# A change to a kernel

A Trainium2 kernel in Tile for eight cores. Each change is traced through the code before it is run; then its result is given, and at the end why.

## The inputs

From the reference program:

~~~python
D_MODEL = 1024
BATCH = 1
SEQ = 512
DEPTH = 2
NORM_EPS = 1e-6
D_FF = 2816
FFN_RES_SCALE = 0.5
A_HEADS = 8
A_HEAD_DIM = 64
A_PATTERNS = ((128, 1), (512, 4), (2048, 16))
A_BLOCK = 128
B_HEADS = 4
B_HEAD_DIM = 128
B_CONV = 4
B_CHUNK = 64
C_D_INNER = 2 * D_MODEL
C_HEAD_DIM = 64
C_HEADS = C_D_INNER // C_HEAD_DIM
C_GROUPS = 4
C_STATE = 128
C_CONV = 4
C_CHUNK = 64
A_WIDTH = A_HEADS * A_HEAD_DIM
B_WIDTH = B_HEADS * B_HEAD_DIM
EVEN_IN = 3 * A_WIDTH + 4 * B_WIDTH + 2 * B_HEADS
C_XBC = C_D_INNER + 2 * C_GROUPS * C_STATE
ODD_IN = C_D_INNER + C_XBC + C_HEADS
N_EVEN = (DEPTH + 1) // 2
N_ODD = DEPTH // 2
kernel_name = 'hybrid_dilated_attn_gdn_mamba2_trunk'
_drawn_inputs = setup_float32
def setup_float32(seed: int = 0) -> dict:
    key = jax.random.key(0)
    ks = iter(jax.random.split(key, 24))
    def nrm(shape, scale):
        return scale * jax.random.normal(next(ks), shape, jnp.float32)
    x = nrm((BATCH, SEQ, D_MODEL), 1.0)
    norm_w = 1.0 + nrm((DEPTH, 6, D_MODEL), 0.05)
    ffn_w_gate = nrm((DEPTH, 2, D_MODEL, D_FF), D_MODEL ** -0.5)
    ffn_w_up = nrm((DEPTH, 2, D_MODEL, D_FF), D_MODEL ** -0.5)
    ffn_w_down = nrm((DEPTH, 2, D_FF, D_MODEL), D_FF ** -0.5)
    even_w_in = nrm((N_EVEN, D_MODEL, EVEN_IN), D_MODEL ** -0.5)
    even_conv_w = nrm((N_EVEN, B_CONV, 3 * B_WIDTH), B_CONV ** -0.5)
    even_a_log = jnp.log(jax.random.uniform(next(ks), (N_EVEN, B_HEADS), jnp.float32, 1.0, 16.0))
    even_dt_bias = _dt_bias(next(ks), (N_EVEN, B_HEADS))
    even_head_norm_w = 1.0 + nrm((N_EVEN, B_HEAD_DIM), 0.05)
    even_w_out = nrm((N_EVEN, A_WIDTH + B_WIDTH, D_MODEL), (A_WIDTH + B_WIDTH) ** -0.5)
    odd_w_in = nrm((N_ODD, D_MODEL, ODD_IN), D_MODEL ** -0.5)
    odd_conv_w = nrm((N_ODD, C_CONV, C_XBC), C_CONV ** -0.5)
    odd_conv_b = nrm((N_ODD, C_XBC), 0.02)
    odd_dt_bias = _dt_bias(next(ks), (N_ODD, C_HEADS))
    odd_a_log = jnp.log(jax.random.uniform(next(ks), (N_ODD, C_HEADS), jnp.float32, 1.0, 16.0))
    odd_d_skip = 1.0 + nrm((N_ODD, C_HEADS), 0.05)
    odd_out_norm_w = 1.0 + nrm((N_ODD, C_D_INNER), 0.05)
    odd_w_out = nrm((N_ODD, C_D_INNER, D_MODEL), C_D_INNER ** -0.5)
    return {'x': x, 'norm_w': norm_w, 'ffn_w_gate': ffn_w_gate, 'ffn_w_up': ffn_w_up,
            'ffn_w_down': ffn_w_down, 'even_w_in': even_w_in, 'even_conv_w': even_conv_w,
            'even_a_log': even_a_log, 'even_dt_bias': even_dt_bias, 'even_head_norm_w': even_head_norm_w,
            'even_w_out': even_w_out, 'odd_w_in': odd_w_in, 'odd_conv_w': odd_conv_w,
            'odd_conv_b': odd_conv_b, 'odd_dt_bias': odd_dt_bias, 'odd_a_log': odd_a_log,
            'odd_d_skip': odd_d_skip, 'odd_out_norm_w': odd_out_norm_w, 'odd_w_out': odd_w_out}
def setup_float32(seed=0):
    import zlib
    import numpy as np
    out = dict(_drawn_inputs(seed))
    spreads = {}
    factors = {'odd_conv_b': 4.005, 'odd_d_skip': 2.7}
    for name, (base, spread) in spreads.items():
        noise = np.random.default_rng([zlib.crc32(name.encode()), seed]).standard_normal(out[name].shape)
        drawn = base * np.exp(spread * noise) if base else spread * noise
        out[name] = jnp.asarray(drawn.astype(out[name].dtype))
    for name, factor in factors.items():
        out[name] = (out[name] * factor).astype(out[name].dtype)
    return out
def setup_inputs():
    return {k: jnp.asarray(v).astype(jnp.bfloat16) for k, v in setup_float32(0).items()}
~~~

## The kernel

This version passes the check below. Parts that the changes do not touch are left out, as marked.

~~~python
import numpy as np
import concourse.bass as bass
from concourse import mybir
from concourse.kernels.custom_comms.mesh import tile_mesh_einops_device
BF = mybir.dt.bfloat16
F32 = mybir.dt.float32
ALU = mybir.AluOpType
ACTF = mybir.ActivationFunctionType
G8 = [list(range(8))]
NB = 2
TB = 512 // NB
TO = TB // 8
NCH = TB // 128
EPS = 1e-6
LOFF = (0, 128, 384, 768)
ALL8 = ("core_a", "core_b", "hbm")
def input_shard_spec():
    return {
        "ffn_w_gate": (None, None, None, ALL8),
        "ffn_w_up": (None, None, None, ALL8),
        "ffn_w_down": (None, None, ALL8, None),
        "even_a_log": (None, ("core_a", "core_b")),
        "even_dt_bias": (None, ("core_a", "core_b")),
        "even_head_norm_w": (None, "hbm"),
        "odd_dt_bias": (None, ALL8),
        "odd_a_log": (None, ALL8),
        "odd_d_skip": (None, ALL8),
    }
# ... lines 29 to 46 left out
def kernel(tc, ins, outs):
# ... lines 48 to 51 left out
    with st:
        wp = st.enter_context(tc.sbuf_pool(name="wp", bufs=1))
        sb = st.enter_context(tc.sbuf_pool(name="sb", bufs=2))
        mx = st.enter_context(tc.sbuf_pool(name="mx", bufs=1))
        pm = st.enter_context(tc.psum_pool(name="pm", bufs=3))
# ... lines 57 to 59 left out
        V, S, T, P = nc.vector, nc.scalar, nc.tensor, nc.gpsimd
        S.preload_act_table_set("natural_log_exp_and_others")
        live, done, now = [], set(), [0.0]
        def spawn(g, t, prio):
            live.append([t, len(live), g, prio])
        def wait(key):
            while key not in done:
                yield 0.0, 0.2
        def pmt(shape, name="mm"):
            return pm.tile(shape, F32, name=name, tag="mm")
        smb = [psm.tile([128, 512], F32, name=f"smb{i}") for i in range(3)]
        trb = psm.tile([128, 1024], BF, name="trb")
        pfb = psm.tile([128, 512], F32, name="pfb")
        ring = {"sm": 0, "tr": 0}
        def view(t, off, shape):
            n = int(np.prod(shape[1:]))
            ap = t[0:shape[0], off:off + n]
            if len(shape) == 3:
                ap = ap.rearrange("p (a b) -> p a b", a=shape[1])
            return ap
        def pstt(shape):
            return smt(shape)
        def pft(shape, b):
            return view(pfb, b * 256, shape)
        def smt(shape):
            k = ring["sm"]
            ring["sm"] = (k + 1) % 6
            return view(smb[k // 2], (k % 2) * 256, shape)
        def ptt(shape):
            k = ring["tr"]
            ring["tr"] = 1 - k
            return view(trb, k * 512, shape)
        pid = nc.partition_id()
        gid = pid // 2
        xo = sb.tile([64, 1024], BF, name="xo", tag="lg")
# ... lines 95 to 98 left out
        ident_f = wp.tile([128, 128], F32, name="ident_f")
        nc.sync.dma_start(out=ident_f[:], in_=nc.inline_tensor(ident_n, name="c_ident")[:, :])
        rows1 = wp.tile([128, 128], BF, name="rows1")
        rows2 = wp.tile([32, 128], BF, name="rows2")
# ... lines 103 to 106 left out
        def alloc_ffn(f):
            g_t = wp.tile([128, 8, 352], BF, name=f"wg{f}", tag=f"wg{f % 2}")
            u_t = wp.tile([128, 8, 352], BF, name=f"wu{f}", tag=f"wu{f % 2}")
            d_t = wp.tile([128, 3, 1024], BF, name=f"wd{f}", tag=f"wd{f % 2}")
            wg.append(g_t)
            wu.append(u_t)
            wd.append(d_t)
        bulk = []
        def bl(dst, src):
            i = nc.sync.dma_start(out=dst, in_=src)
            if len(bulk) >= 3:
                tc.add_manual_dep(i.ins, bulk[-3].ins.name, mybir.DependencyInfo(mybir.DependencyClass.Sync, mybir.DependencyReason.DATA), reason="bulk load window")
            bulk.append(i)
        def load_ffn(f, pieces=4):
            alloc_ffn(f)
            l, k = f // 2, f % 2
            n = 8 // pieces
            for i in range(pieces):
                ks = slice(i * n * 128, (i + 1) * n * 128)
                bl(wg[f][:, i * n:(i + 1) * n, :], ins["ffn_w_gate"][l, k, ks, :].rearrange("(k p) n -> p k n", p=128))
                bl(wu[f][:, i * n:(i + 1) * n, :], ins["ffn_w_up"][l, k, ks, :].rearrange("(k p) n -> p k n", p=128))
            for i in range(2):
                bl(wd[f][:, i, :], ins["ffn_w_down"][l, k, i * 128:(i + 1) * 128, :])
            bl(wd[f][0:96, 2, :], ins["ffn_w_down"][l, k, 256:352, :])
        load_ffn(0, 4)
        wE = wp.tile([128, 8, 578], BF, name="wE")
        ewi = ins["even_w_in"]
        def load_cols(dst, src, c0, off, n):
            bl(dst[:, :, c0:c0 + n], src[0, :, bass.ds(off, n)].rearrange("(k p) n -> p k n", p=128))
# ... lines 136 to 144 left out
        hcol = wp.tile([128, 4], BF, name="hcol")
# ... lines 146 to 148 left out
        ocol = wp.tile([128, 10], BF, name="ocol")
# ... lines 150 to 163 left out
        triu = wp.tile([128, 128], F32, name="triu")
        neg = wp.tile([128, 128], F32, name="neg")
        levf = sb.tile([128, 7, 128], F32, name="levf", tag="snd")
        lev = wp.tile([128, 7, 128], BF, name="lev")
        logc = wp.tile([128, 1280], F32, name="logc")
# ... lines 169 to 172 left out
        woE = wp.tile([128, 8, 1024], BF, name="woE")
# ... lines 174 to 177 left out
        wO = wp.tile([128, 8, 772], BF, name="wO")
# ... lines 179 to 184 left out
        woA = wp.tile([128, 8, 1024], BF, name="woA")
        for r in range(8):
            bl(woA[:, r, :], ins["odd_w_out"][0, 0 + r * 128:0 + (r + 1) * 128, :])
        ident = wp.tile([128, 128], BF, name="ident")
        V.tensor_copy(ident[:], ident_f[:])
        ones = wp.tile([128, 128], BF, name="ones")
        V.memset(ones[:], 1.0)
        ones_f = wp.tile([128, 128], F32, name="ones_f")
        P.memset(ones_f[:], 1.0)
        eps = wp.tile([128, 1], F32, name="eps")
        V.memset(eps[:], EPS)
        one_c = wp.tile([128, 1], F32, name="one_c")
        V.memset(one_c[:], 1.0)
        cols = wp.tile([128, 128], F32, name="cols")
# ... lines 199 to 205 left out
        h = wp.tile([128, NB, 8, TO], F32, name="h")
# ... lines 207 to 211 left out
        def wb(idx):
            return cols[:, idx * 8:(idx + 1) * 8].unsqueeze(2).broadcast_to([128, 8, TO])
        def cb(t):
            return t[:].unsqueeze(1).broadcast_to([128, 8, TO])
        def rms_rs(sq):
            ps = pstt([128, TO])
            for c in range(8):
                T.matmul(ps[:], lhsT=ones[:], rhs=sq[:, c, :], start=c == 0, stop=c == 7)
            rs = sb.tile([128, TO], F32, name="rs")
            S.activation(rs[:], ps[:], ACTF.Ln, bias=eps[:], scale=1.0 / 1024)
            S.activation(rs[:], rs[:], ACTF.Exp, scale=-0.5)
            return rs
        def a2a(dst, src, b):
            tile_mesh_einops_device(tc, dst, src, rearrange="R P S F -> S P R F", replica_groups=G8, stream=f"s{b}")
        def ag(dst, src, b):
            tile_mesh_einops_device(tc, dst, src, repeat="R P F -> S P R F", replica_groups=G8, stream=f"s{b}")
        def pre(b, idx):
            hb = h[:, b, :, :]
            sq = sb.tile([128, 8, TO], BF, name="sq")
            S.activation(sq[:], hb, ACTF.Square)
            y = sb.tile([128, 8, TO], F32, name="ypre")
            V.tensor_mul(y[:], hb, wb(idx))
            yield 0.0, 0.45
            rs = rms_rs(sq)
            yield 0.2, 0.6
            xs = sb.tile([128, 8, TO], BF, name="xs")
            V.tensor_mul(xs[:], y[:], cb(rs))
            xT = sb.tile([128, 8, 8, TO], BF, name=f"xT{b}", bufs=1)
            ag(xT[:].rearrange("p r k t -> p r (k t)"), xs[:].rearrange("p k t -> p (k t)"), b)
            yield 0.0, 5.0
            return xT
        def post(b, f3, idx):
            sq = sb.tile([128, 8, TO], BF, name="sq")
            S.activation(sq[:], f3, ACTF.Square)
            y = sb.tile([128, 8, TO], F32, name="ypre")
            V.tensor_mul(y[:], f3, wb(idx))
            yield 0.0, 0.45
            rs = rms_rs(sq)
            yield 0.2, 0.6
            V.tensor_mul(y[:], y[:], cb(rs))
            V.tensor_add(h[:, b, :, :], h[:, b, :, :], y[:])
            yield 0.0, 0.9
        def proj(ps, w_t, c0, n, xT):
            for k in range(8):
                T.matmul(ps.rearrange("p (r t) -> p r t", r=8), lhsT=w_t[:, k, c0:c0 + n], rhs=xT[:, :, k, :], start=k == 0, stop=k == 7)
        def ffn(b, f, xT):
            hT = sb.tile([128, 3, TB], BF, name="hT")
            fin = None
            for m in range(3):
                n = 128 if m < 2 else 96
                pgu = pmt([128, 2, TB])
                proj(pgu[0:n, 0, :], wg[f], m * 128, n, xT)
                sg = sigm(pgu[0:n, 0, :], TB, 0, n)
                yield 1.05, 0.0
                proj(pgu[0:n, 1, :], wu[f], m * 128, n, xT)
                if fin:
                    fin()
                def fin(m=m, n=n, pgu=pgu, sg=sg):
                    V.tensor_mul(sg[0:n, :], pgu[0:n, 0, :], sg[0:n, :])
                    V.tensor_mul(hT[0:n, m, :], pgu[0:n, 1, :], sg[0:n, :])
                yield 1.05, 0.8 if m == 2 else 0.0
            fin()
            yield 0.0, 0.9
            snd = sb.tile([128, 2, 8, 4, TO], BF, name="snd")
            rec = sb.tile([128, 2, 8, 4 * TO], BF, name=f"rec{b}", bufs=1)
            for c2 in range(4):
                pd = pmt([128, 2, TB])
# ... lines 279 to 297 left out
        cols2 = wp.tile([128, 64], F32, name="cols2")
        hcf = wp.tile([128, 4], F32, name="hcf")
        ocf = wp.tile([128, 10], F32, name="ocf")
        dg = [wp.tile([128, 12, 128], BF, name="dgE")]
        def prep():
            V.tensor_copy(lev[:], levf[:])
            cps = ptt([128, 128])
            T.transpose(cps[:], rows1[:], ident[:])
            V.tensor_copy(cols2[:, 0:32], cps[:, 96:128])
            cps2 = ptt([128, 32])
            T.transpose(cps2[:], rows2[:], ident[0:32, 0:32])
            V.tensor_copy(cols2[:, 32:64], cps2[:])
            V.tensor_copy(hcf[64:128, 0:1], hcol[64:128, 0:1])
            V.tensor_copy(hcf[:, 1:2], hcol[:, 1:2])
            S.activation(hcf[:, 2:3], hcol[:, 2:3], ACTF.Exp)
            V.tensor_scalar(out=hcf[:, 2:3], in0=hcf[:, 2:3], scalar1=-1.0, scalar2=None, op0=ALU.mult)
            V.tensor_copy(ocf[:, 0:4], ocol[:, 0:4])
            V.tensor_copy(ocf[:, 8:10], ocol[:, 8:10])
            S.activation(ocf[:, 4:8], ocol[:, 4:8], ACTF.Exp)
            V.tensor_scalar(out=ocf[:, 4:8], in0=ocf[:, 4:8], scalar1=-1.0, scalar2=None, op0=ALU.mult)
            yield 0.2, 0.5
            for t in range(12):
                V.tensor_scalar(out=dg[0][:, t, :], in0=ident[:], scalar1=cols2[:, t:t + 1], scalar2=None, op0=ALU.mult)
                if t % 4 == 3:
                    yield 0.0, 1.0
            done.add("prep")
            yield from wait("attn1")
            dg.append(wp.tile([128, 16, 128], BF, name="dgO", tag="logc"))
            for t in range(16):
                V.tensor_scalar(out=dg[1][:, t, :], in0=ident[:], scalar1=cols2[:, 12 + t:13 + t], scalar2=None, op0=ALU.mult)
                yield 0.0, 1.0
            done.add("prep2")
        def sigm(src, n, p0=0, p1=128, bias=None, keep=False):
            xm = sb.tile([128, n], F32, name="sgx", bufs=3)
            if bias is None:
                V.tensor_scalar(out=xm[p0:p1], in0=src, scalar1=-40.0, scalar2=None, op0=ALU.max)
            else:
                V.tensor_scalar(out=xm[p0:p1], in0=src, scalar1=bias, scalar2=-40.0, op0=ALU.add, op1=ALU.max)
            if keep:
                e = sb.tile([128, n], F32, name="sge", bufs=2)
            else:
                e = xm
            S.activation(e[p0:p1], xm[p0:p1], ACTF.Exp, scale=-1.0)
            S.activation(e[p0:p1], e[p0:p1], ACTF.Ln, bias=one_c[p0:p1])
            sg = sb.tile([128, n], BF, name="sg", bufs=3)
            S.activation(sg[p0:p1], e[p0:p1], ACTF.Exp, scale=-1.0)
            return (sg, xm) if keep else sg
        def conv(ps, raw, d0, b, n=128, o=0):
            t0 = 3 + b * TB
            for s in range(4):
                T.matmul(ps, lhsT=dg[o][0:n, d0 + 3 - s, 0:n], rhs=raw[0:n, t0 - s:t0 - s + TB], start=s == 0, stop=s == 3)
        def softplus(dst, src, n):
            ab = sb.tile([128, n], F32, name="spab")
            S.activation(ab[:], src, ACTF.Abs)
            S.activation(ab[:], ab[:], ACTF.Exp, scale=-1.0)
            S.activation(ab[:], ab[:], ACTF.Ln, bias=one_c[:])
            V.scalar_tensor_tensor(out=dst, in0=src, scalar=0.0, in1=ab[:], op0=ALU.max, op1=ALU.add)
        qT = mx.tile([64, 512], BF, name="qT")
        kT = mx.tile([64, 512], BF, name="kT")
        va = mx.tile([128, 4, 64], BF, name="va")
        raws = [mx.tile([128, 515], BF, name=f"raw{i}", tag=f"raw{i}") for i in range(3)]
# ... lines 359 to 363 left out
        def attn(b):
            pays = state["pay"][b]
            for c in range(NCH):
                qt = b * NCH + c
                nk = (qt + 1) * 128
                pss2 = pmt([128, 512])
                T.matmul(pss2[:, 0:nk], lhsT=qT[:, qt * 128:(qt + 1) * 128], rhs=kT[:, 0:nk], start=True, stop=True)
                lg = sb.tile([128, 512], F32, name="lg")
                mxc = sb.tile([128, 3], F32, name="mxc")
                V.tensor_add(lg[:, 0:nk], pss2[:, 0:nk], logc[:, LOFF[qt]:LOFF[qt] + nk])
                V.tensor_reduce(out=mxc[:, 0:1], in_=lg[:, 0:nk], axis=mybir.AxisListType.X, op=ALU.max, negate=True)
                yield 0.1 + 0.06 * qt, 1.3 + 0.2 * qt
                pr = sb.tile([128, 512], BF, name="pr")
                S.activation(pr[:, 0:nk], lg[:, 0:nk], ACTF.Exp, bias=mxc[:, 0:1], accum_out=mxc[:, 1:2])
                yield 0.0, 0.9
                V.reciprocal(mxc[:, 2:3], mxc[:, 1:2])
                V.tensor_scalar(out=pr[:, 0:nk], in0=pr[:, 0:nk], scalar1=mxc[:, 2:3], scalar2=None, op0=ALU.mult)
                yield 0.0, 0.8
                ppt = ptt([128, 4, 128])
                for kk in range(qt + 1):
                    T.transpose(ppt[:, kk, :], pr[:, kk * 128:(kk + 1) * 128], ident[:])
                pT = sb.tile([128, 4, 128], BF, name="pT")
                S.copy(pT[:, 0:qt + 1, :], ppt[:, 0:qt + 1, :])
                yield 0.1 * (qt + 1), 0.9
                pao = smt([64, 128])
                for kk in range(qt + 1):
                    T.matmul(pao[:], lhsT=va[:, kk, :], rhs=pT[:, kk, :], start=kk == 0, stop=kk == qt)
                S.copy(pays[0:64, c * 4:(c + 1) * 4, 0, :], pao[:].rearrange("p (s t) -> p s t", s=4))
                yield 0.06 * (qt + 1), 0.5
            done.add(f"attn{b}")
        def even(b, xT):
            tb = slice(b * TB, (b + 1) * TB)
            yield from wait("prep")
            if b:
                yield from wait("raw0")
            for i in (1, 0):
                ps = pmt([128, TB])
                proj(ps[:], wE, 128 + 128 * i, 128, xT)
                (S.copy if i else V.tensor_copy)(raws[i][:, 3 + b * TB:3 + (b + 1) * TB], ps[:])
                yield 1.05, 0.0
            ps = pmt([128, TB])
            proj(ps[0:66, :], wE, 512, 66, xT)
            vag = sb.tile([66, TB], F32, name="vag", bufs=1)
            V.tensor_copy(vag[:], ps[0:66, :])
            yield 1.05, 0.0
            qk = sb.tile([128, 2, TB], BF, name="qk")
            psk = pmt([128, TB])
            conv(psk[:], raws[1], 4, b)
            sgk = sigm(psk[:], TB)
            yield 0.55, 0.0
            pv = smt([128, NCH, 66])
            for c in range(NCH):
                T.transpose(pv[:, c, :], vag[:, c * 128:(c + 1) * 128], ident_f[0:66, 0:66])
            gat = sb.tile([128, NCH, 2], F32, name="gat")
# ... lines 418 to 420 left out
            psq = pmt([128, TB])
            conv(psq[:], raws[0], 0, b)
            sgq = sigm(psq[:], TB)
            yield 0.55, 0.0
            V.tensor_mul(qk[:, 1, :], psk[:], sgk[:])
            sq2 = sb.tile([128, 2, TB], BF, name="sq2")
            V.tensor_mul(sq2[:, 1, :], qk[:, 1, :], qk[:, 1, :])
            ps = pmt([128, TB])
            proj(ps[:], wE, 384, 128, xT)
            S.copy(raws[2][0:64, 3 + b * TB:3 + (b + 1) * TB], ps[0:64, :])
            done.add(f"raw{b}")
            sz = sb.tile([128, TB], BF, name="sz")
            sgz = sigm(ps[64:128, :], TB, 64, 128)
            yield 1.05, 0.0
            V.tensor_mul(qk[:, 0, :], psq[:], sgq[:])
            V.tensor_mul(sq2[:, 0, :], qk[:, 0, :], qk[:, 0, :])
            V.tensor_mul(sz[64:128, :], ps[64:128, :], sgz[64:128, :])
            beta = sb.tile([128, NCH], F32, name="beta")
            V.tensor_scalar(out=beta[:], in0=gat[:, :, 0], scalar1=-40.0, scalar2=None, op0=ALU.max)
            S.activation(beta[:], beta[:], ACTF.Exp, scale=-1.0)
            S.activation(beta[:], beta[:], ACTF.Ln, bias=one_c[:])
            S.activation(beta[:], beta[:], ACTF.Exp, scale=-1.0)
            xa = sb.tile([128, NCH], F32, name="xa")
            V.tensor_scalar(out=xa[:], in0=gat[:, :, 1], scalar1=hcf[:, 1:2], scalar2=None, op0=ALU.add)
            gg = sb.tile([128, NCH], F32, name="gg")
            softplus(gg[:], xa[:], NCH)
            V.tensor_scalar(out=gg[:], in0=gg[:], scalar1=hcf[:, 2:3], scalar2=None, op0=ALU.mult)
            betab = sb.tile([128, NCH], BF, name="betab")
            V.tensor_copy(betab[:], beta[:])
            yield 0.0, 0.2
            ps = pmt([128, TB])
# ... lines 452 to 455 left out
            pn = pmt([128, 2, TB])
            for i in (1, 0):
                T.matmul(pn[:, i, :], lhsT=ones[:], rhs=sq2[:, i, :], start=True, stop=True)
            rn = sb.tile([128, 2, TB], BF, name="rn")
            S.activation(pn[:], pn[:], ACTF.Ln, bias=eps[:])
            S.activation(rn[:], pn[:], ACTF.Exp, scale=-0.5)
            yield 0.3, 0.0
            pay = sb.tile([128, 8, 2, TO], BF, name="payE")
            state["pay"][b] = pay
            spawn(attn(b), now[0] + 0.3, 2 * b + 1)
            ps = pmt([128, TB])
            conv(ps[0:64, :], raws[2], 8, b, 64)
            vT = sb.tile([64, TB], BF, name="vT")
            sg = sigm(ps[0:64, :], TB, 0, 64)
            yield 0.55, 0.0
            pc = smt([128, 2, NCH])
            T.matmul(pc[:, 0, :], lhsT=triu[:], rhs=gg[:], start=True, stop=True)
            T.matmul(pc[:, 1, :], lhsT=ones_f[:], rhs=gg[:], start=True, stop=True)
            prow = pmt([128, 2, NCH, 128])
            for c in range(NCH):
                T.matmul(prow[:, 0, c, :], lhsT=gg[:, c:c + 1].broadcast_to([128, 128]), rhs=triu[:], start=True, stop=True)
                T.matmul(prow[:, 1, c, :], lhsT=betab[:, c:c + 1].broadcast_to([128, 128]), rhs=ident[:], start=True, stop=True)
            gc = sb.tile([128, 2, NCH], F32, name="gc")
            V.tensor_copy(gc[:], pc[:])
            dm = sb.tile([128, NCH, 128], F32, name="dm")
            for c in range(NCH):
                V.scalar_tensor_tensor(out=dm[:, c, :], in0=prow[:, 0, c, :], scalar=gc[:, 0, c:c + 1], in1=neg[:], op0=ALU.subtract, op1=ALU.add)
            br = sb.tile([128, NCH, 128], BF, name="br")
            S.copy(br[:], prow[:, 1, :, :])
            dT = sb.tile([128, NCH, 128], BF, name="dT")
            S.activation(dT[:], dm[:], ACTF.Exp)
            qh = sb.tile([128, TB], BF, name="qh")
            kh = sb.tile([128, TB], BF, name="kh")
            V.tensor_mul(kh[:], qk[:, 1, :], rn[:, 1, :])
            yield 0.6, 1.0
            dTb = sb.tile([128, NCH, 128], BF, name="dTb")
            V.tensor_mul(dTb[:], dT[:], br[:])
            V.scalar_tensor_tensor(out=qh[:], in0=qk[:, 0, :], scalar=dks, in1=rn[:, 0, :], op0=ALU.mult, op1=ALU.mult)
            er = sb.tile([128, NCH, 128], BF, name="er")
            S.activation(er[:], prow[:, 0, :, :], ACTF.Exp)
            ex = sb.tile([128, 3, NCH], F32, name="ex")
            S.activation(ex[:, 0:2, :], gc[:], ACTF.Exp)
            Xs, lTs, pgs = [], [], []
            for c in range(NCH):
# ... lines 500 to 502 left out
                aT = sb.tile([128, 128], BF, name="aT")
                V.tensor_mul(aT[:], pg[:, 0, :], dTb[:, c, :])
                lT = sb.tile([128, 7, 128], BF, name=f"lT{b}{c}", bufs=1)
                V.tensor_mul(lT[:], aT[:].unsqueeze(1).broadcast_to([128, 7, 128]), lev[:])
                X = sb.tile([128, 2, 128], BF, name=f"X{b}{c}")
# ... lines 508 to 514 left out
            qd = sb.tile([128, TB], BF, name="qd")
            beg = sb.tile([128, NCH], F32, name="beg")
            def side():
                V.tensor_mul(vT[:], pst_v[0:64, :], sg[0:64, :])
                dl = sb.tile([128, NCH], F32, name="dl")
                V.tensor_sub(dl[:], gc[:, 1, :], gc[:, 0, :])
                S.activation(ex[:, 2, :], dl[:], ACTF.Exp)
                V.tensor_mul(beg[:], beta[:], ex[:, 0, :])
                yield
                for c in range(NCH):
                    cs = slice(c * 128, (c + 1) * 128)
                    pt = ptt([128, 192])
                    T.transpose(pt[:, 0:128], kh[:, cs], ident[:])
                    T.transpose(pt[:, 128:192], vT[:, cs], ident[0:64, 0:64])
                    kb = sb.tile([128, 128], BF, name="kb", bufs=4)
                    kd = sb.tile([128, 128], BF, name="kd", bufs=4)
                    bv = sb.tile([128, 64], BF, name="bv", bufs=4)
                    S.activation(kb[:], pt[:, 0:128], ACTF.Copy, scale=beg[:, c:c + 1])
                    S.activation(kd[:], pt[:, 0:128], ACTF.Copy, scale=ex[:, 2, c:c + 1])
                    V.tensor_scalar(out=bv[:], in0=pt[:, 128:192], scalar1=beta[:, c:c + 1], scalar2=None, op0=ALU.mult)
                    kbs.append(kb)
                    kds.append(kd)
                    bvs.append(bv)
                    yield
                    pq = smt([128, 128])
                    T.matmul(pq[:], lhsT=kh[:, cs], rhs=qh[:, cs], start=True, stop=True)
                    qkT = sb.tile([128, 128], BF, name="qkT", bufs=4)
                    V.tensor_mul(qkT[:], pq[:], dT[:, c, :])
                    qkTs.append(qkT)
                    yield
                V.tensor_mul(qd[:], qh[:], er[:].rearrange("p c t -> p (c t)"))
            pst_v = ps
            sd = side()
            for l in range(1, 7):
                pzs, Zs = [], []
                for c in range(NCH):
                    pz = smt([128, 128])
                    T.matmul(pz[:], lhsT=lTs[c][:, l, :], rhs=Xs[c][:, 0, :], start=True, stop=True)
                    Z = sb.tile([128, 128], BF, name=f"Z{c}")
# ... lines 554 to 556 left out
                for c in range(NCH):
                    X, Z = Xs[c], Zs[c]
                    px = smt([128, 2, 128])
                    X2 = sb.tile([128, 2, 128], BF, name=f"X{b}{c}")
# ... lines 561 to 571 left out
            if b:
                yield from wait("gdn0")
            for c in range(NCH):
                cs = slice(c * 128, (c + 1) * 128)
                ss8 = slice(c * 4, (c + 1) * 4)
                TT = Xs[c][:, 1, :]
# ... lines 578 to 580 left out
                wT = sb.tile([128, 128], BF, name="wT")
# ... lines 582 to 587 left out
                vn = sb.tile([128, 64], BF, name="vn")
# ... lines 589 to 591 left out
                if b * NCH + c < 3:
                    pS = smt([128, 64])
                    T.matmul(pS[:], lhsT=kds[c][:], rhs=vn[:], start=True, stop=True)
                    Sn = sb.tile([128, 64], BF, name="Sst", bufs=3)
# ... lines 596 to 604 left out
                osq = sb.tile([128, 128], BF, name="osq")
# ... lines 606 to 613 left out
                yield 0.06, 0.3
            yield from wait(f"attn{b}")
            rec = sb.tile([128, 8, 2, TO], BF, name="recE")
            a2a(rec[:].rearrange("p r a t -> p r (a t)"), pay[:].rearrange("p r a t -> p r (a t)"), b)
            yield 0.0, 3.5
            ss = sb.tile([128, 4, TO], F32, name="ss4")
# ... lines 620 to 623 left out
            of = sb.tile([128, 8, TO], BF, name="ofE")
# ... lines 625 to 637 left out
        def odd(b, xT):
            if not oraw:
                for i in range(4):
                    oraw.append(mx.tile([128, 515], BF, name=f"oraw{i}", tag=f"raw{i}"))
                    V.memset(oraw[i][:, 0:3], 0.0)
            yield from wait("prep2")
            if b:
                yield from wait("oraw0")
            sz = sb.tile([128, 2, TB], BF, name="osz")
            xc = sb.tile([128, 4, TB], BF, name="xc", tag=f"lT{b}0", bufs=1)
            pend = []
            def flush(k):
                while len(pend) > k:
                    pend.pop(0)()
            def cv(i):
                ps = pmt([128, TB])
                conv(ps[:], oraw[i], 4 * i, b, o=1)
                sg, xb = sigm(ps[:], TB, bias=cols2[:, 32 + i:33 + i], keep=True)
                pend.append(lambda: V.tensor_mul(xc[:, i, :], xb[:], sg[:]))
            def raw(i):
                ps = pmt([128, TB])
                proj(ps[:], wO, 256 + 128 * i, 128, xT)
                (S.copy if i % 2 else V.tensor_copy)(oraw[i][:, 3 + b * TB:3 + (b + 1) * TB], ps[:])
            def zz(i):
                ps = pmt([128, TB])
                proj(ps[:], wO, 128 * i, 128, xT)
                sg = sigm(ps[:], TB)
                pend.append(lambda: V.tensor_mul(sz[:, i, :], ps[:], sg[:]))
            ps = pmt([128, TB])
            proj(ps[0:4, :], wO, 768, 4, xT)
            dtr = sb.tile([4, TB], F32, name="dtr", bufs=1)
            V.tensor_copy(dtr[:], ps[0:4, :])
            yield 1.05, 0.0
            raw(2)
            yield 1.05, 0.0
            pv = smt([128, NCH, 4])
            for c in range(NCH):
                T.transpose(pv[:, c, :], dtr[:, c * 128:(c + 1) * 128], ident_f[0:4, 0:4])
            xa = sb.tile([128, NCH, 4], F32, name="oxa")
            V.tensor_add(xa[:], pv[:], ocf[:, 0:4].unsqueeze(1).broadcast_to([128, NCH, 4]))
            raw(3)
            yield 1.1, 0.0
            cv(2)
            yield 0.55, 0.0
            raw(0)
            yield 1.05, 0.0
            cv(3)
            flush(1)
            yield 0.55, 0.0
            raw(1)
            done.add(f"oraw{b}")
            yield 1.05, 0.0
            cv(0)
# ... lines 691 to 693 left out
            dt = sb.tile([128, n4], F32, name="odt")
            softplus(dt[:], xa[:].rearrange("p c h -> p (c h)"), n4)
            aa = sb.tile([128, n4], F32, name="oaa")
# ... lines 697 to 700 left out
            ac = sb.tile([128, 2, n4], F32, name="oac")
            V.tensor_copy(ac[:], pc[:])
            eal = sb.tile([128, n4], F32, name="eal")
            S.activation(eal[:], ac[:, 1, :], ACTF.Exp)
            ed = sb.tile([128, n4], F32, name="oed")
            V.tensor_sub(ed[:], ac[:, 1, :], ac[:, 0, :])
            S.activation(ed[:], ed[:], ACTF.Exp)
            cv(1)
            flush(1)
            yield 0.9, 0.0
            pay = sb.tile([128, 8, 2, TO], BF, name="payO", tag="payE")
            pres = []
            for c in range(NCH):
                cs = slice(c * 128, (c + 1) * 128)
                h4 = slice(c * 4, c * 4 + 4)
                prow = pmt([128, 4, 128])
                for hd in range(4):
                    T.matmul(prow[:, hd, :], lhsT=aa[:, c * 4 + hd:c * 4 + hd + 1].broadcast_to([128, 128]), rhs=triu[:], start=True, stop=True)
                dm = sb.tile([128, 4, 128], F32, name="odm", tag="lg")
                for hd in range(4):
                    V.scalar_tensor_tensor(out=dm[:, hd, :], in0=prow[:, hd, :], scalar=ac[:, 0, c * 4 + hd:c * 4 + hd + 1], in1=neg[:], op0=ALU.subtract, op1=ALU.add)
                er = sb.tile([128, 4, 128], BF, name="oer", tag="dm")
                S.activation(er[:], prow[:], ACTF.Exp)
                E = sb.tile([128, 4, 128], BF, name="oE", tag="rn")
                S.activation(E[:], dm[:], ACTF.Exp)
                yield 0.9, 0.0
                zz(c)
# ... lines 728 to 734 left out
                xdt = sb.tile([128, 4, 64], BF, name="xdt", tag="qh")
                V.tensor_mul(xdt[:], pt[:, 0:256].rearrange("p (h d) -> p h d", h=4), dt[:, h4].unsqueeze(2).broadcast_to([128, 4, 64]))
                xde = sb.tile([128, 4, 64], BF, name="xde", tag="kh")
                V.tensor_mul(xde[:], xdt[:], ed[:, h4].unsqueeze(2).broadcast_to([128, 4, 64]))
                Bt = sb.tile([128, 128], BF, name="Bt")
                S.copy(Bt[:], pt[:, 256:384])
                M = sb.tile([128, 4, 128], BF, name="oM", tag="sq2")
                V.tensor_mul(M[:], pcb[:].unsqueeze(1).broadcast_to([128, 4, 128]), E[:])
                Cd = sb.tile([128, 4, 128], BF, name="oCd", tag="qk")
                V.tensor_mul(Cd[:], xc[:, 3, cs].unsqueeze(1).broadcast_to([128, 4, 128]), er[:])
                pres.append((xdt, xde, Bt, M, Cd))
                yield 0.35, 0.0
            flush(0)
            if b:
                yield from wait("ssd0")
            for c in range(NCH):
                cs = slice(c * 128, (c + 1) * 128)
# ... lines 752 to 754 left out
                if b * NCH + c < 3:
                    pS = smt([128, 4, 64])
                    T.matmul(pS[:].rearrange("p h d -> p (h d)"), lhsT=Bt[:], rhs=xde[:].rearrange("p h d -> p (h d)"), start=True, stop=True)
                    Sn = sb.tile([128, 4, 64], BF, name="oS", tag="qd", bufs=2)
                    if Sp is None:
                        V.tensor_copy(Sn[:], pS[:])
                    else:
                        tmp = sb.tile([128, 4, 64], F32, name="oSt", tag="vag", bufs=1)
                        V.tensor_mul(tmp[:], Sp[:], eal[:, h4].unsqueeze(2).broadcast_to([128, 4, 64]))
                        V.tensor_add(Sn[:], tmp[:], pS[:])
                    ostate["S"] = Sn
                py = smt([128, 2, 128])
# ... lines 767 to 773 left out
                for j in range(2):
                    yt = sb.tile([128, 128], BF, name="oyt", tag="vT")
# ... lines 776 to 778 left out
            rec = sb.tile([128, 8, 2, TO], BF, name="recO", tag="recE")
# ... lines 780 to 782 left out
            sq = sb.tile([128, 16, TO], BF, name="osq16", tag="pr")
            V.tensor_mul(sq[:], rk, rk)
            yw = sb.tile([128, 16, TO], F32, name="oyw", tag="lg")
# ... lines 786 to 790 left out
            rs = sb.tile([128, 4, TO], F32, name="ors", tag="ss4")
# ... lines 792 to 794 left out
            yn = sb.tile([128, 16, TO], BF, name="oyn", tag="pT")
# ... lines 796 to 798 left out
            for c in range(8):
                if c == 4:
                    yield 1.8, 0.0
                for r in range(16):
                    T.matmul(pf[:, c, :], lhsT=(woA if r < 8 else woB[0])[:, r % 8, c * 128:(c + 1) * 128], rhs=yn[:, r, :], start=r == 0, stop=r == 15)
            yield 1.8, 0.1
            return pf[:]
        def final(b):
            ot = sb.tile([TO, 1024], BF, name="ot", tag="lg")
            for hf in range(2):
                po = pmt([TO, 512])
                for c in range(4):
                    T.transpose(po[:, c * 128:(c + 1) * 128], h[:, b, hf * 4 + c, :], ident_f[:])
                (S.copy if hf else V.tensor_copy)(ot[:, hf * 512:(hf + 1) * 512], po[:])
            og = wp.tile([TO, 8, 1024], BF, name=f"og{b}", tag="woA" if b else "woE")
            ag(og[:], ot[:], b)
            nc.sync.dma_start(out=out[0, b * TB:(b + 1) * TB, :].rearrange("(r p) n -> p r n", p=TO), in_=og[:])
        def block(b, loads):
            xT = yield from pre(b, 0)
            for f, mixer in ((0, even), (1, None), (2, odd), (3, None)):
                pf = yield from ffn(b, f, xT)
                yield from post(b, pf, (1, 5, 7, 11)[f])
                if f == 3:
                    break
                xT = yield from pre(b, (2, 6, 8)[f])
                loads[f]()
                if mixer is not None:
                    pf = yield from mixer(b, xT)
                    yield from post(b, pf, 3 if f == 0 else 9)
                    xT = yield from pre(b, 4 if f == 0 else 10)
                    loads[4 + f]()
            final(b)
        def nothing():
            pass
        def load_woB():
            woB.append(wp.tile([128, 8, 1024], BF, name="woB", tag="woE"))
            for r in range(8):
                bl(woB[0][:, r, :], ins["odd_w_out"][0, 1024 + r * 128:1024 + (r + 1) * 128, :])
# ... lines 837 to 840 left out
        spawn(prep(), 14.0, 4)
        pe = 0.0
        while live:
            g = min(live, key=lambda e: (max(e[0], pe), e[3], e[0]))
            t0 = max(g[0], pe)
            now[0] = t0
            try:
                c, lat = next(g[2])
                if c:
                    pe = t0 + c
                g[0] = t0 + c + lat
            except StopIteration:
                live.remove(g)
~~~

## The check

Each version is built for the chip and then run in the instruction-level simulator with its race detector on. The run must end, and the outputs must be finite and agree with the reference within bounds. A version can fail by a data race, a semaphore race, a deadlock, NaN or inf, wrong values, a read of memory that it has not written, or a refusal by the build. The simulator fills memory that was never written with NaN and refuses most reads of bytes that still belong to an earlier tile. Tile gives a tile its slot at its first write; tiles of one tag take their slots in the order in which the code first writes them, while other ready work may be reordered; a deadlock over slots is found when the kernel is built.

## Change 1, to the kernel above

~~~diff
--- before.py
+++ after.py
@@ -65,8 +65,16 @@
         def wait(key):
             while key not in done:
                 yield 0.0, 0.2
-        def pmt(shape, name="mm"):
-            return pm.tile(shape, F32, name=name, tag="mm")
+        held = [0]
+        def pmt(shape, hold=0):
+            assert held[0] < 3
+            held[0] += hold
+            return pm.tile(shape, F32, name="mm", tag="mm")
+        def rel():
+            held[0] -= 1
+        def mm():
+            while held[0] >= 3:
+                yield 0.0, 0.1
         smb = [psm.tile([128, 512], F32, name=f"smb{i}") for i in range(3)]
         trb = psm.tile([128, 1024], BF, name="trb")
         pfb = psm.tile([128, 512], F32, name="pfb")
@@ -259,22 +267,25 @@
             fin = None
             for m in range(3):
                 n = 128 if m < 2 else 96
-                pgu = pmt([128, 2, TB])
+                yield from mm()
+                pgu = pmt([128, 2, TB], 1)
                 proj(pgu[0:n, 0, :], wg[f], m * 128, n, xT)
-                sg = sigm(pgu[0:n, 0, :], TB, 0, n)
                 yield 1.05, 0.0
                 proj(pgu[0:n, 1, :], wu[f], m * 128, n, xT)
                 if fin:
                     fin()
+                sg = sigm(pgu[0:n, 0, :], TB, 0, n)
                 def fin(m=m, n=n, pgu=pgu, sg=sg):
                     V.tensor_mul(sg[0:n, :], pgu[0:n, 0, :], sg[0:n, :])
                     V.tensor_mul(hT[0:n, m, :], pgu[0:n, 1, :], sg[0:n, :])
-                yield 1.05, 0.8 if m == 2 else 0.0
+                    rel()
+                yield 1.05, 1.9 if m == 2 else 0.0
             fin()
             yield 0.0, 0.9
             snd = sb.tile([128, 2, 8, 4, TO], BF, name="snd")
             rec = sb.tile([128, 2, 8, 4 * TO], BF, name=f"rec{b}", bufs=1)
             for c2 in range(4):
+                yield from mm()
                 pd = pmt([128, 2, TB])
                 for cc in range(2):
                     c = c2 * 2 + cc
@@ -328,7 +339,7 @@
                 yield 0.0, 1.0
             done.add("prep2")
         def sigm(src, n, p0=0, p1=128, bias=None, keep=False):
-            xm = sb.tile([128, n], F32, name="sgx", bufs=3)
+            xm = sb.tile([128, n], F32, name="sgx", bufs=4)
             if bias is None:
                 V.tensor_scalar(out=xm[p0:p1], in0=src, scalar1=-40.0, scalar2=None, op0=ALU.max)
             else:
@@ -339,7 +350,7 @@
                 e = xm
             S.activation(e[p0:p1], xm[p0:p1], ACTF.Exp, scale=-1.0)
             S.activation(e[p0:p1], e[p0:p1], ACTF.Ln, bias=one_c[p0:p1])
-            sg = sb.tile([128, n], BF, name="sg", bufs=3)
+            sg = sb.tile([128, n], BF, name="sg", bufs=4)
             S.activation(sg[p0:p1], e[p0:p1], ACTF.Exp, scale=-1.0)
             return (sg, xm) if keep else sg
         def conv(ps, raw, d0, b, n=128, o=0):
@@ -366,6 +377,7 @@
             for c in range(NCH):
                 qt = b * NCH + c
                 nk = (qt + 1) * 128
+                yield from mm()
                 pss2 = pmt([128, 512])
                 T.matmul(pss2[:, 0:nk], lhsT=qT[:, qt * 128:(qt + 1) * 128], rhs=kT[:, 0:nk], start=True, stop=True)
                 lg = sb.tile([128, 512], F32, name="lg")
@@ -397,17 +409,20 @@
             if b:
                 yield from wait("raw0")
             for i in (1, 0):
+                yield from mm()
                 ps = pmt([128, TB])
                 proj(ps[:], wE, 128 + 128 * i, 128, xT)
                 (S.copy if i else V.tensor_copy)(raws[i][:, 3 + b * TB:3 + (b + 1) * TB], ps[:])
                 yield 1.05, 0.0
+            yield from mm()
             ps = pmt([128, TB])
             proj(ps[0:66, :], wE, 512, 66, xT)
-            vag = sb.tile([66, TB], F32, name="vag", bufs=1)
+            vag = sb.tile([66, TB], F32, name="vag")
             V.tensor_copy(vag[:], ps[0:66, :])
             yield 1.05, 0.0
             qk = sb.tile([128, 2, TB], BF, name="qk")
-            psk = pmt([128, TB])
+            yield from mm()
+            psk = pmt([128, TB], 1)
             conv(psk[:], raws[1], 4, b)
             sgk = sigm(psk[:], TB)
             yield 0.55, 0.0
@@ -418,14 +433,17 @@
             V.tensor_copy(gat[:], pv[:, :, 64:66])
             S.copy(va[:, b * NCH:(b + 1) * NCH, :], pv[:, :, 0:64])
             yield 0.2, 0.0
-            psq = pmt([128, TB])
+            yield from mm()
+            psq = pmt([128, TB], 1)
             conv(psq[:], raws[0], 0, b)
             sgq = sigm(psq[:], TB)
             yield 0.55, 0.0
             V.tensor_mul(qk[:, 1, :], psk[:], sgk[:])
+            rel()
             sq2 = sb.tile([128, 2, TB], BF, name="sq2")
             V.tensor_mul(sq2[:, 1, :], qk[:, 1, :], qk[:, 1, :])
-            ps = pmt([128, TB])
+            yield from mm()
+            ps = pmt([128, TB], 1)
             proj(ps[:], wE, 384, 128, xT)
             S.copy(raws[2][0:64, 3 + b * TB:3 + (b + 1) * TB], ps[0:64, :])
             done.add(f"raw{b}")
@@ -435,6 +453,8 @@
             V.tensor_mul(qk[:, 0, :], psq[:], sgq[:])
             V.tensor_mul(sq2[:, 0, :], qk[:, 0, :], qk[:, 0, :])
             V.tensor_mul(sz[64:128, :], ps[64:128, :], sgz[64:128, :])
+            rel()
+            rel()
             beta = sb.tile([128, NCH], F32, name="beta")
             V.tensor_scalar(out=beta[:], in0=gat[:, :, 0], scalar1=-40.0, scalar2=None, op0=ALU.max)
             S.activation(beta[:], beta[:], ACTF.Exp, scale=-1.0)
@@ -448,11 +468,13 @@
             betab = sb.tile([128, NCH], BF, name="betab")
             V.tensor_copy(betab[:], beta[:])
             yield 0.0, 0.2
+            yield from mm()
             ps = pmt([128, TB])
             proj(ps[:], wE, 0, 128, xT)
             S.activation(qT[:, tb], ps[0:64, :], ACTF.Copy, scale=qs)
             V.tensor_copy(kT[:, tb], ps[64:128, :])
             yield 1.05, 0.0
+            yield from mm()
             pn = pmt([128, 2, TB])
             for i in (1, 0):
                 T.matmul(pn[:, i, :], lhsT=ones[:], rhs=sq2[:, i, :], start=True, stop=True)
@@ -463,15 +485,17 @@
             pay = sb.tile([128, 8, 2, TO], BF, name="payE")
             state["pay"][b] = pay
             spawn(attn(b), now[0] + 0.3, 2 * b + 1)
-            ps = pmt([128, TB])
+            yield from mm()
+            ps = pmt([128, TB], 1)
             conv(ps[0:64, :], raws[2], 8, b, 64)
             vT = sb.tile([64, TB], BF, name="vT")
             sg = sigm(ps[0:64, :], TB, 0, 64)
             yield 0.55, 0.0
+            yield from mm()
+            prow = pmt([128, 2, NCH, 128], 1)
             pc = smt([128, 2, NCH])
             T.matmul(pc[:, 0, :], lhsT=triu[:], rhs=gg[:], start=True, stop=True)
             T.matmul(pc[:, 1, :], lhsT=ones_f[:], rhs=gg[:], start=True, stop=True)
-            prow = pmt([128, 2, NCH, 128])
             for c in range(NCH):
                 T.matmul(prow[:, 0, c, :], lhsT=gg[:, c:c + 1].broadcast_to([128, 128]), rhs=triu[:], start=True, stop=True)
                 T.matmul(prow[:, 1, c, :], lhsT=betab[:, c:c + 1].broadcast_to([128, 128]), rhs=ident[:], start=True, stop=True)
@@ -493,6 +517,7 @@
             V.scalar_tensor_tensor(out=qh[:], in0=qk[:, 0, :], scalar=dks, in1=rn[:, 0, :], op0=ALU.mult, op1=ALU.mult)
             er = sb.tile([128, NCH, 128], BF, name="er")
             S.activation(er[:], prow[:, 0, :, :], ACTF.Exp)
+            rel()
             ex = sb.tile([128, 3, NCH], F32, name="ex")
             S.activation(ex[:, 0:2, :], gc[:], ACTF.Exp)
             Xs, lTs, pgs = [], [], []
@@ -516,6 +541,7 @@
             beg = sb.tile([128, NCH], F32, name="beg")
             def side():
                 V.tensor_mul(vT[:], pst_v[0:64, :], sg[0:64, :])
+                rel()
                 dl = sb.tile([128, NCH], F32, name="dl")
                 V.tensor_sub(dl[:], gc[:, 1, :], gc[:, 0, :])
                 S.activation(ex[:, 2, :], dl[:], ACTF.Exp)
@@ -659,15 +685,17 @@
                 proj(ps[:], wO, 256 + 128 * i, 128, xT)
                 (S.copy if i % 2 else V.tensor_copy)(oraw[i][:, 3 + b * TB:3 + (b + 1) * TB], ps[:])
             def zz(i):
-                ps = pmt([128, TB])
+                ps = pmt([128, TB], 1)
                 proj(ps[:], wO, 128 * i, 128, xT)
                 sg = sigm(ps[:], TB)
-                pend.append(lambda: V.tensor_mul(sz[:, i, :], ps[:], sg[:]))
+                pend.append(lambda: (V.tensor_mul(sz[:, i, :], ps[:], sg[:]), rel()))
+            yield from mm()
             ps = pmt([128, TB])
             proj(ps[0:4, :], wO, 768, 4, xT)
-            dtr = sb.tile([4, TB], F32, name="dtr", bufs=1)
+            dtr = sb.tile([4, TB], F32, name="dtr", tag="vag")
             V.tensor_copy(dtr[:], ps[0:4, :])
             yield 1.05, 0.0
+            yield from mm()
             raw(2)
             yield 1.05, 0.0
             pv = smt([128, NCH, 4])
@@ -675,18 +703,24 @@
                 T.transpose(pv[:, c, :], dtr[:, c * 128:(c + 1) * 128], ident_f[0:4, 0:4])
             xa = sb.tile([128, NCH, 4], F32, name="oxa")
             V.tensor_add(xa[:], pv[:], ocf[:, 0:4].unsqueeze(1).broadcast_to([128, NCH, 4]))
+            yield from mm()
             raw(3)
             yield 1.1, 0.0
+            yield from mm()
             cv(2)
             yield 0.55, 0.0
+            yield from mm()
             raw(0)
             yield 1.05, 0.0
+            yield from mm()
             cv(3)
             flush(1)
             yield 0.55, 0.0
+            yield from mm()
             raw(1)
             done.add(f"oraw{b}")
             yield 1.05, 0.0
+            yield from mm()
             cv(0)
             flush(1)
             yield 0.55, 0.0
@@ -705,6 +739,7 @@
             ed = sb.tile([128, n4], F32, name="oed")
             V.tensor_sub(ed[:], ac[:, 1, :], ac[:, 0, :])
             S.activation(ed[:], ed[:], ACTF.Exp)
+            yield from mm()
             cv(1)
             flush(1)
             yield 0.9, 0.0
@@ -713,6 +748,7 @@
             for c in range(NCH):
                 cs = slice(c * 128, (c + 1) * 128)
                 h4 = slice(c * 4, c * 4 + 4)
+                yield from mm()
                 prow = pmt([128, 4, 128])
                 for hd in range(4):
                     T.matmul(prow[:, hd, :], lhsT=aa[:, c * 4 + hd:c * 4 + hd + 1].broadcast_to([128, 128]), rhs=triu[:], start=True, stop=True)
@@ -724,6 +760,7 @@
                 E = sb.tile([128, 4, 128], BF, name="oE", tag="rn")
                 S.activation(E[:], dm[:], ACTF.Exp)
                 yield 0.9, 0.0
+                yield from mm()
                 zz(c)
                 flush(1)
                 yield 1.05, 0.0
@@ -732,15 +769,15 @@
                     T.transpose(pt[:, i * 128:(i + 1) * 128], xc[:, i, cs], ident[:])
                 pcb = smt([128, 128])
                 T.matmul(pcb[:], lhsT=xc[:, 2, cs], rhs=xc[:, 3, cs], start=True, stop=True)
-                xdt = sb.tile([128, 4, 64], BF, name="xdt", tag="qh")
+                xdt = sb.tile([128, 4, 64], BF, name="xdt", tag=("qh", "sz")[c])
                 V.tensor_mul(xdt[:], pt[:, 0:256].rearrange("p (h d) -> p h d", h=4), dt[:, h4].unsqueeze(2).broadcast_to([128, 4, 64]))
-                xde = sb.tile([128, 4, 64], BF, name="xde", tag="kh")
+                xde = sb.tile([128, 4, 64], BF, name="xde", tag=("kh", "er")[c])
                 V.tensor_mul(xde[:], xdt[:], ed[:, h4].unsqueeze(2).broadcast_to([128, 4, 64]))
-                Bt = sb.tile([128, 128], BF, name="Bt")
+                Bt = sb.tile([128, 128], BF, name="Bt", bufs=4)
                 S.copy(Bt[:], pt[:, 256:384])
-                M = sb.tile([128, 4, 128], BF, name="oM", tag="sq2")
+                M = sb.tile([128, 4, 128], BF, name="oM", tag=("sq2", "pr")[c])
                 V.tensor_mul(M[:], pcb[:].unsqueeze(1).broadcast_to([128, 4, 128]), E[:])
-                Cd = sb.tile([128, 4, 128], BF, name="oCd", tag="qk")
+                Cd = sb.tile([128, 4, 128], BF, name="oCd", tag=("qk", "pT")[c])
                 V.tensor_mul(Cd[:], xc[:, 3, cs].unsqueeze(1).broadcast_to([128, 4, 128]), er[:])
                 pres.append((xdt, xde, Bt, M, Cd))
                 yield 0.35, 0.0
@@ -759,7 +796,7 @@
                     if Sp is None:
                         V.tensor_copy(Sn[:], pS[:])
                     else:
-                        tmp = sb.tile([128, 4, 64], F32, name="oSt", tag="vag", bufs=1)
+                        tmp = sb.tile([128, 4, 64], F32, name="oSt", tag="vag")
                         V.tensor_mul(tmp[:], Sp[:], eal[:, h4].unsqueeze(2).broadcast_to([128, 4, 64]))
                         V.tensor_add(Sn[:], tmp[:], pS[:])
                     ostate["S"] = Sn
@@ -801,11 +838,14 @@
                     yield 1.8, 0.0
                 for r in range(16):
                     T.matmul(pf[:, c, :], lhsT=(woA if r < 8 else woB[0])[:, r % 8, c * 128:(c + 1) * 128], rhs=yn[:, r, :], start=r == 0, stop=r == 15)
+            done.add(f"odd{b}")
             yield 1.8, 0.1
             return pf[:]
         def final(b):
+            yield from wait("odd1")
             ot = sb.tile([TO, 1024], BF, name="ot", tag="lg")
             for hf in range(2):
+                yield from mm()
                 po = pmt([TO, 512])
                 for c in range(4):
                     T.transpose(po[:, c * 128:(c + 1) * 128], h[:, b, hf * 4 + c, :], ident_f[:])
@@ -827,7 +867,7 @@
                     yield from post(b, pf, 3 if f == 0 else 9)
                     xT = yield from pre(b, 4 if f == 0 else 10)
                     loads[4 + f]()
-            final(b)
+            yield from final(b)
         def nothing():
             pass
         def load_woB():
@@ -840,14 +880,15 @@
         spawn(block(1, last), 1.0, 2)
         spawn(prep(), 14.0, 4)
         pe = 0.0
-        while live:
-            g = min(live, key=lambda e: (max(e[0], pe), e[3], e[0]))
-            t0 = max(g[0], pe)
-            now[0] = t0
-            try:
-                c, lat = next(g[2])
-                if c:
-                    pe = t0 + c
-                g[0] = t0 + c + lat
-            except StopIteration:
-                live.remove(g)
+        with tc.manual_schedule(engines={mybir.EngineType.PE, mybir.EngineType.Activation, mybir.EngineType.DVE, mybir.EngineType.Pool}):
+            while live:
+                g = min(live, key=lambda e: (max(e[0], pe), e[3], e[0]))
+                t0 = max(g[0], pe)
+                now[0] = t0
+                try:
+                    c, lat = next(g[2])
+                    if c:
+                        pe = t0 + c
+                    g[0] = t0 + c + lat
+                except StopIteration:
+                    live.remove(g)
~~~

### Trace

1. Hunks in order.
   - `pmt` drops its name argument and gains `hold`, an assert and the counter `held`. `rel` and `mm` are new. All concern the three slots of pool `pm`.
   - ffn: `pgu` is held, `sigm` moves behind the second `proj` and `fin`, the last wait becomes 1.9, and `mm` precedes `pd`.
   - `sgx` and `sg` go from 3 to 4 buffers.
   - attn: `mm` before `pss2`.
   - even: `mm` everywhere; `psk`, `psq`, the z `ps`, the v `ps` and `prow` are held; `vag` goes to 2 buffers; `prow` is taken before `pc`.
   - odd: `mm` calls; `zz` holds its tile; `dtr` and `oSt` use tag `vag` with 2 buffers; `Bt` gets 4; the c=1 copies of `xdt`, `xde`, `M`, `Cd` move to `sz`, `er`, `pr`, `pT`.
   - final becomes a generator that waits for `odd1`, which odd now adds.
   - The driver loop runs under `manual_schedule` for PE, Activation, DVE and Pool.

2. What the last hunk means: the four engines follow the order of the code. A data dependency points back to earlier code, so it cannot close a cycle. A slot can: if a tile's first write needs a slot whose old tile has a reader issued later, and that reader waits on this write or on work behind it, that write blocks for ever. Every tag live across a yield needs counting.

3. `pm`, 3 slots. Unheld tiles must have all readers issued before a yield.
   - `pss2`: `tensor_add` is in the same segment.
   - `raw`, `cv`: copy or `sigm` at once. `cv` keeps `xb`, which is SBUF.
   - q/k `ps`: both readers before the yield. `pn`: both activations too.
   - odd `prow`: four subtractions and one Exp precede the yield. `po`: copied at once.
   - With at most 2 held and the newest transient, one slot is always freed by earlier code. The readers of `pd` are left out (partly left out: ffn).

4. Does a `rel` come before a last reader? `psk`: after `V.tensor_mul(qk[:, 1, :], psk[:], sgk[:])`. `psq` and z `ps`: two calls after `sz` is formed. `prow`: readers `dm`, `br`, `er`, then `rel()`. v `ps`: `V.tensor_mul(vT[:], pst_v...)`, then `rel()`. `zz`: the lambda's tuple runs the multiply first. `fin`: last statement. The counts balance.

5. Can `mm` spin for ever? Holdings while waiting: ffn at m=1 holds `pgu` 0, so 1; even before `psq` holds `psk`, 1; before z `ps` holds `psq`, 1; before `prow` holds v `ps`, 1; odd before c=1's `prow` or `zz(1)` holds `zz(0)`, 1; attn 0. Two blocks waiting hold 2, and `held[0] >= 3` is false. At 3, one block holds 2 and reaches its `rel` without another `mm`. Each spin adds 0.1 to its time, so others run. The assert is safe because a printed `pmt` follows its `mm` without a yield; `zz`, `cv` and `raw` get theirs from the caller.

6. `sg`, 4 slots. ffn: sigm(m) now follows fin(m-1), so one is live. even: `sgk` and `sgq` make two; `sgz` comes after the `psk` multiply, so again two. odd: `pend` reaches two before `flush(1)`: cv2+cv3, cv3+cv0, cv0+cv1, cv1+zz0, zz0+zz1. The bound is 2+2=4. `sgx` with `keep` has the same bound; `sge` is consumed within its segment. With 4 slots two blocks do not jam.

7. Do odd's tags meet even's or attn's tiles? odd passes `wait("prep2")`, and prep adds it only after `wait("attn1")`, so all `lg`, `pr`, `pT` tiles of attn(1) have been issued; those of attn(0) have been too, since even(0) itself waits for `attn0` before odd(0), and odd(1) waits for `oraw0`. Per block in odd: `qh`, `kh`, `sq2`, `qk` hold the c=0 set, and `sz`, `er`, `pr`, `pT` the c=1 set; NCH is 2. Two slots serve two blocks. A block 1 still in even holds at most one of each.
   - `osq16` (tag `pr`) and `oyn` (tag `pT`) come after the block's own loop over `pres`, so still one per block.
   - `oer` on `dm` and `oE` on `rn` are read by `Cd` and `M` before the next c.
   - `Bt`: 2 per block against 4.
   - `vag`: `dtr` is dead at the transposes; `oSt` lives in one segment.
   - `lg`: `odm` is transient, `oyw` one per block.
   - `qd`: `Sp` and `Sn` fill 2 slots; the next `Sn` takes the slot before `Sp`.

8. `levf` occupies one `snd` slot until prep copies it, and prep starts at 14.0 with priority 4. Block 0's `snd` takes the other slot. Block 1's `snd` could need `levf`'s. By hand: block 0 projects 6.3 to 12.6, block 1 follows, interleaved with block 0's `pd` work, until about 22. Its new wait of 1.9 leaves PE free, and prep's first statement, `V.tensor_copy(lev[:], levf[:])`, is issued there. Block 0's send should also be issued by then. No cycle appears.

9. Weight tags. `og0` takes `woE`, occupied by `woB`, whose last readers are odd(1)'s matmuls. Without a wait, code order would block; `yield from wait("odd1")` covers it, and `done.add` sits behind the loop over c. `og1` on `woA` is covered too. `dgO` on `logc` follows attn1. The callers of `load_woB` are left out.

10. Do new delays break Python-level order? attn(1) reads `kT[:, 0:nk]` including block 0's half. even(1) starts after `raw0`; even(0) then needs one more segment to write its half, while even(1) needs about seven. Order holds. `pc` after `prow`: matmuls and `gc` copy share a segment, so the `smt` ring of 6 cannot overwrite it.

11. Banks. `prow` is 2·2·128·4 = 2048 bytes, one bank. The `pfb` halves share a bank, but each group over r runs start to stop without a yield, so under fixed PE order no other `start` lands inside it. The Trainium skill's PSUM page warns exactly of two groups open at once in one bank; here they are closed.

12. Space. Growth: `sgx` +1024, `sg` +512, `Bt` +512, `vag` +1024, `dtr` −1024, net +2048 bytes. Printed tiles: weights 89184, rest of `wp` about 16060, `mx` about 6780, `sb` about 96800; near 208800 of about 212,800 (about 208 KiB usable, per the SBUF page). About 4 KiB remains, and left-out tiles prevent a closed total. This is a real remaining risk.

13. Weighing. No printed line leads to a fault. The riskiest accesses are the held PSUM tiles under fixed order, closed by `while held[0] >= 3` with at most one tile held per waiting block, and `og0` on `woE`, closed by `wait("odd1")`. Were it to fail, a slot deadlock in unprinted lines comes first, space second. The forecast is a pass.

Verdict before the run: it passes the check (chance of passing: 77 in 100).

### Result

The version passed the check.

## Why change 1 passed

A near version deadlocked:

~~~text
concourse.bass_interp.DeadlockException: Deadlock detected!
Tile mm_390 (needed by I-391, InstMatmult from kernel.py::256) is waiting for a slot of tag 'mm' (without tag= or offset=, a tile's tag is its name) of pool 'pm' (bufs=3); all of that tag's slots are held by mm_328, mm_344, mm_375.
Tile wg2_720 (needed by I-723, InstDMACopy from kernel.py::116) is waiting for a slot of tag 'wg0' of pool 'wp' (bufs=1); all of that tag's slots are held by wg0_132.
Tile wu2_721 (needed by I-724, InstDMACopy from kernel.py::116) is waiting for a slot of tag 'wu0' of pool 'wp' (bufs=1); all of that tag's slots are held by wu0_133.
[cut]
~~~

From that version to this one (the hunks that bear on the fault; 13 others are left out):

~~~diff
--- before.py
+++ after.py
@@ -66,6 +66,14 @@
             while key not in done:
                 yield 0.0, 0.2
-        def pmt(shape, name="mm"):
-            return pm.tile(shape, F32, name=name, tag="mm")
+        held = [0]
+        def pmt(shape, hold=0):
+            assert held[0] < 3
+            held[0] += hold
+            return pm.tile(shape, F32, name="mm", tag="mm")
+        def rel():
+            held[0] -= 1
+        def mm():
+            while held[0] >= 3:
+                yield 0.0, 0.1
         smb = [psm.tile([128, 512], F32, name=f"smb{i}") for i in range(3)]
         trb = psm.tile([128, 1024], BF, name="trb")
@@ -260,15 +268,17 @@
             for m in range(3):
                 n = 128 if m < 2 else 96
-                pgu = pmt([128, 2, TB])
+                yield from mm()
+                pgu = pmt([128, 2, TB], 1)
                 proj(pgu[0:n, 0, :], wg[f], m * 128, n, xT)
-                sg = sigm(pgu[0:n, 0, :], TB, 0, n)
                 yield 1.05, 0.0
                 proj(pgu[0:n, 1, :], wu[f], m * 128, n, xT)
                 if fin:
                     fin()
+                sg = sigm(pgu[0:n, 0, :], TB, 0, n)
                 def fin(m=m, n=n, pgu=pgu, sg=sg):
                     V.tensor_mul(sg[0:n, :], pgu[0:n, 0, :], sg[0:n, :])
                     V.tensor_mul(hT[0:n, m, :], pgu[0:n, 1, :], sg[0:n, :])
-                yield 1.05, 0.8 if m == 2 else 0.0
+                    rel()
+                yield 1.05, 1.9 if m == 2 else 0.0
             fin()
             yield 0.0, 0.9
@@ -276,4 +286,5 @@
             rec = sb.tile([128, 2, 8, 4 * TO], BF, name=f"rec{b}", bufs=1)
             for c2 in range(4):
+                yield from mm()
                 pd = pmt([128, 2, TB])
                 for cc in range(2):
@@ -367,4 +378,5 @@
                 qt = b * NCH + c
                 nk = (qt + 1) * 128
+                yield from mm()
                 pss2 = pmt([128, 512])
                 T.matmul(pss2[:, 0:nk], lhsT=qT[:, qt * 128:(qt + 1) * 128], rhs=kT[:, 0:nk], start=True, stop=True)
@@ -398,15 +410,18 @@
                 yield from wait("raw0")
             for i in (1, 0):
+                yield from mm()
                 ps = pmt([128, TB])
                 proj(ps[:], wE, 128 + 128 * i, 128, xT)
                 (S.copy if i else V.tensor_copy)(raws[i][:, 3 + b * TB:3 + (b + 1) * TB], ps[:])
                 yield 1.05, 0.0
+            yield from mm()
             ps = pmt([128, TB])
             proj(ps[0:66, :], wE, 512, 66, xT)
-            vag = sb.tile([66, TB], F32, name="vag", bufs=1)
+            vag = sb.tile([66, TB], F32, name="vag")
             V.tensor_copy(vag[:], ps[0:66, :])
             yield 1.05, 0.0
             qk = sb.tile([128, 2, TB], BF, name="qk")
-            psk = pmt([128, TB])
+            yield from mm()
+            psk = pmt([128, TB], 1)
             conv(psk[:], raws[1], 4, b)
             sgk = sigm(psk[:], TB)
@@ -419,12 +434,15 @@
             S.copy(va[:, b * NCH:(b + 1) * NCH, :], pv[:, :, 0:64])
             yield 0.2, 0.0
-            psq = pmt([128, TB])
+            yield from mm()
+            psq = pmt([128, TB], 1)
             conv(psq[:], raws[0], 0, b)
             sgq = sigm(psq[:], TB)
             yield 0.55, 0.0
             V.tensor_mul(qk[:, 1, :], psk[:], sgk[:])
+            rel()
             sq2 = sb.tile([128, 2, TB], BF, name="sq2")
             V.tensor_mul(sq2[:, 1, :], qk[:, 1, :], qk[:, 1, :])
-            ps = pmt([128, TB])
+            yield from mm()
+            ps = pmt([128, TB], 1)
             proj(ps[:], wE, 384, 128, xT)
             S.copy(raws[2][0:64, 3 + b * TB:3 + (b + 1) * TB], ps[0:64, :])
@@ -436,4 +454,6 @@
             V.tensor_mul(sq2[:, 0, :], qk[:, 0, :], qk[:, 0, :])
             V.tensor_mul(sz[64:128, :], ps[64:128, :], sgz[64:128, :])
+            rel()
+            rel()
             beta = sb.tile([128, NCH], F32, name="beta")
             V.tensor_scalar(out=beta[:], in0=gat[:, :, 0], scalar1=-40.0, scalar2=None, op0=ALU.max)
@@ -464,13 +486,15 @@
             state["pay"][b] = pay
             spawn(attn(b), now[0] + 0.3, 2 * b + 1)
-            ps = pmt([128, TB])
+            yield from mm()
+            ps = pmt([128, TB], 1)
             conv(ps[0:64, :], raws[2], 8, b, 64)
             vT = sb.tile([64, TB], BF, name="vT")
             sg = sigm(ps[0:64, :], TB, 0, 64)
             yield 0.55, 0.0
+            yield from mm()
+            prow = pmt([128, 2, NCH, 128], 1)
             pc = smt([128, 2, NCH])
             T.matmul(pc[:, 0, :], lhsT=triu[:], rhs=gg[:], start=True, stop=True)
             T.matmul(pc[:, 1, :], lhsT=ones_f[:], rhs=gg[:], start=True, stop=True)
-            prow = pmt([128, 2, NCH, 128])
             for c in range(NCH):
                 T.matmul(prow[:, 0, c, :], lhsT=gg[:, c:c + 1].broadcast_to([128, 128]), rhs=triu[:], start=True, stop=True)
@@ -494,4 +518,5 @@
             er = sb.tile([128, NCH, 128], BF, name="er")
             S.activation(er[:], prow[:, 0, :, :], ACTF.Exp)
+            rel()
             ex = sb.tile([128, 3, NCH], F32, name="ex")
             S.activation(ex[:, 0:2, :], gc[:], ACTF.Exp)
@@ -517,4 +542,5 @@
             def side():
                 V.tensor_mul(vT[:], pst_v[0:64, :], sg[0:64, :])
+                rel()
                 dl = sb.tile([128, NCH], F32, name="dl")
                 V.tensor_sub(dl[:], gc[:, 1, :], gc[:, 0, :])
@@ -843,5 +883,5 @@
         with tc.manual_schedule(engines={mybir.EngineType.PE, mybir.EngineType.Activation, mybir.EngineType.DVE, mybir.EngineType.Pool}):
             while live:
-                g = min(live, key=lambda e: (max(e[0], pe), e[0], e[3]))
+                g = min(live, key=lambda e: (max(e[0], pe), e[3], e[0]))
                 t0 = max(g[0], pe)
                 now[0] = t0
~~~

The easiest place to break is pool `pm`, with three slots. Under `tc.manual_schedule` the compute engines keep code order, so a matmul that needs a slot whose last reader is issued later blocks for ever if that reader waits on the matmul or on work behind it. That rule follows from the code and the message.

An ffn block takes the next `pgu` before `fin` reads the previous one, so it briefly owns two, and two blocks can ask for four. In `even`, `psk`, `psq`, the z `ps`, the v `ps` and `prow` also live across yields.

The passing version counts such tiles with `hold`. `while held[0] >= 3: yield` stops a block before it asks for a slot. A block waiting there holds at most one tile, so when `held[0]` is 3 the other block holds two and reaches `rel()` without another `mm`. `pd` and `pss2` pass the same gate.

The near version, already manually scheduled, has no counter. Its message says `mm_390` waits while `mm_328`, `mm_344` and `mm_375` own all three slots. The requester is a `proj` matmul. Which tiles the three are is not printed: likely `pgu` tiles or `even` tiles of both blocks. Its sort key put `e[0]` before `e[3]`, which likely alternated the blocks more. The waits on `wg0` and `wu0` likely follow from the blocked readers. This deadlock was found while building, so it says nothing about a chip.

The trace in hindsight. The forecast was right. Step 5 decided it, with step 2's rule and step 3's list of short-lived tiles.

Step 10 is false in two counts. "needs one more segment to write its half": after `raw0`, `even(0)` runs the multiply and `beta` segment, then writes `kT` in the second. "about seven": `even(1)` finishes ten segments before the one that spawns `attn(1)`. The order holds regardless.

Step 7 does not count an `even(1)` `qd` beside odd's two state tiles in that tag. The result settles this, step 8's hand-timed `levf` order and step 12's space doubt for this build only. Steps 3, 9 and 12 lean partly on left-out lines.

To carry over. When engines are pinned to code order, count for each slot tag the tiles whose last reader is issued after a yield, over all interleaved generators. Check that a generator waiting for a slot leaves another able to issue its releasing reads.
